# A change to a kernel

A Trainium2 kernel in raw Bass. Each change is traced through the code before it is run; then its result is given, and at the end why.

## The inputs

From the reference program:

~~~python
D_MODEL = 1024
BATCH = 1
SEQ = 512
DEPTH = 2
CHUNK = 128
RET_HEADS = 4
RET_QK_DIM = 128
RET_V_DIM = 256
RET_QK_WIDTH = RET_HEADS * RET_QK_DIM
RET_V_WIDTH = RET_HEADS * RET_V_DIM
GMLP_GROUPS = 4
GMLP_WIDTH = D_MODEL
GMLP_GROUP_DIM = GMLP_WIDTH // GMLP_GROUPS
POOL_WINDOWS = (2, 4, 8, 16)
POOL_GROUPS = 4
POOL_WIDTH = D_MODEL
POOL_GROUP_DIM = POOL_WIDTH // POOL_GROUPS
N_BRANCH = 3
BRANCH_WIDTH = D_MODEL
D_FF = 4 * D_MODEL
N_MOD = 6
ROPE_BASE = 10000.0
EPS = 1e-6
SPLITS = (RET_QK_WIDTH, RET_QK_WIDTH, RET_V_WIDTH, RET_V_WIDTH,
          GMLP_WIDTH, GMLP_WIDTH, POOL_WIDTH, N_BRANCH * D_MODEL)
D_IN = 2 * RET_QK_WIDTH + 2 * RET_V_WIDTH + 2 * GMLP_WIDTH + POOL_WIDTH + N_BRANCH * D_MODEL
N_A_LAYERS = DEPTH // 2
N_B_LAYERS = DEPTH - N_A_LAYERS
A_HEADS = 16
A_HEAD_DIM = D_MODEL // A_HEADS
A_QKV_WIDTH = 3 * A_HEADS * A_HEAD_DIM
Q_BLOCK = 128
B_GROUPS = ((128, 1), (512, 4), (2048, 16))
B_N_GROUPS = len(B_GROUPS)
B_HEADS_PER_GROUP = 8
def setup_inputs(seed=0):
    out = dict(first_inputs(seed))
    for name, value in second_inputs(seed + 1).items():
        if name != "x":
            out[name + "_2"] = value
    return out
def setup_inputs(seed=0):
    import zlib
    import numpy as np
    out = dict(_drawn_inputs(seed))
    spreads = {}
    factors = {'norm1': 4.821,
     'norm2': 3.449,
     'bs_gmlp': 2.72,
     'vnorm_gmlp': 8.0,
     'b_pool': 29.19,
     'kv_norm_g_2': 3.232,
     'ffn_conv_b_2': 2.869}
    for name, (base, spread) in spreads.items():
        noise = np.random.default_rng([zlib.crc32(name.encode()), seed]).standard_normal(out[name].shape)
        drawn = base * np.exp(spread * noise) if base else spread * noise
        out[name] = __import__('jax').numpy.asarray(drawn.astype(out[name].dtype))
    for name, factor in factors.items():
        out[name] = (out[name] * factor).astype(out[name].dtype)
    return out
~~~

## The kernel

This version passes the check below. Parts that the changes do not touch are left out, as marked.

~~~python
from contextlib import ExitStack, contextmanager
import numpy as np
import concourse.bass as bass
from concourse import mybir
F32 = mybir.dt.float32
F32R = mybir.dt.float32r
I32 = mybir.dt.int32
ACT = mybir.ActivationFunctionType
ALU = mybir.AluOpType
AX = mybir.AxisListType
P = 128
S = 512
D = 1024
KT = D // P
TT = S // P
LAYERS = 2
R_HEADS, R_V = 4, 256
# ... lines 18 to 20 left out
EPS = 1e-6
# ... lines 22 to 37 left out
C_ID, C_ONES, C_FOLD, C_CAUSAL, C_EDGE = 0, P, 2 * P, 3 * P, 4 * P
C_FREQ = C_EDGE + 4 * 16
C_SIGN, C_EPS, C_HALFPI = C_FREQ + 1, C_FREQ + 2, C_FREQ + 3
# ... lines 41 to 45 left out
class Count:
    def __init__(self, start=0):
        self.n, self.off = start, None
    def value(self, back=0):
        return self.n - back if self.off is None else self.off + (self.n - back)
    def next(self, k=1):
        self.n += k
        return self.value()
# ... lines 54 to 68 left out
def build(nc, stream, first, xT, cvec, pos, consts, decay, tables, vec1, ws, bs, vec2, wf, outT):
    with ExitStack() as ctx:
        def sb(name, shape, dt=F32):
            return ctx.enter_context(nc.sbuf_tensor(name, shape, dt))
        def sem(name):
            return ctx.enter_context(nc.semaphore(name))
        raw = sb("raw", [P, RING, TILE])
        hi = sb("hi", [P, RING, TILE], F32R)
        lo = sb("lo", [P, RING, TILE], F32R)
        x = sb("x", [P, KT, S])
        with nc.sbuf_tensor("hH", [P, KT, S], F32R) as hH, nc.sbuf_tensor("hL", [P, KT, S], F32R) as hL:
            pass
        hF = sb("hF", [P, 2 * KT * S])
        with nc.sbuf_tensor("yH", [P, KT, S], F32R) as yH, nc.sbuf_tensor("yL", [P, KT, S], F32R) as yL:
            pass
        yF = sb("yF", [P, 2 * KT * S])
        with nc.sbuf_tensor("halved", [P, 3 * KT, S], F32R) as halved:
            pass
        act3 = sb("act3", [P, 3 * KT, S])
        halfB, halfA, halfM = halved[:, KT:2 * KT], halved[:, 0:KT], halved[:, 2 * KT:3 * KT]
        A, B, M = act3[:, 0:KT], act3[:, KT:2 * KT], act3[:, 2 * KT:3 * KT]
        st = sb("st", [P, 4, S])
        with nc.sbuf_tensor("tabR", [P, 4, S], F32R) as tabR:
            pass
        tab = sb("tab", [P, 3072])
        with nc.sbuf_tensor("scrR", [P, 1280], F32R) as scrR:
            pass
        scr = sb("scr", [P, 1280])
        cst = sb("cst", [P, C_ALL])
        v1 = sb("v1", [P, LAYERS * V_ALL])
        v2 = sb("v2", [P, W_ALL])
        mod = sb("mod", [P, N_ADA])
        geff = sb("geff", [P, 8])
# ... lines 102 to 107 stand in the diff
        cosT, sinT = tab[:, 2048:2560], tab[:, 2560:3072]
        dist, tri = tab[:, 2048:3072], tab[:, 2560:3072]
        wsT = scr[:, 0:512].rearrange("p (g t) -> p g t", g=4)
        bsb = scr[:, 512:1024].rearrange("p (g t) -> p g t", g=4)
        ident, fold = cst[:, C_ID:C_ID + P], cst[:, C_FOLD:C_FOLD + 16]
        zT = tab[:, 0:S]
        rows = tab[:, S:2 * S]
        ones, causal = cst[:, C_ONES:C_ONES + P], cst[:, C_CAUSAL:C_CAUSAL + P]
        edge = cst[:, C_EDGE:C_EDGE + 64].rearrange("p (g t) -> p g t", g=4)
        epsc = cst[:, C_EPS:C_EPS + 1]
        Mf = act3[:, 2 * KT:3 * KT].rearrange("p k s -> p (k s)")
        sT = [Mf[:, h * 1280:(h + 1) * 1280] for h in range(2)]
# ... lines 120 to 125 stand in the diff
        edgeA = st[:, 1]
        stF = st[:].rearrange("p a s -> p (a s)")
        at_j = [0, 512, 896, 1152]
        out_A = lambda p: (act3[:, 17], act3[:, 16]) if p % 2 else (yF[:, S:2 * S], tab[:, 2560:3072])
        pv_bank = lambda p, hp: 4 + hp if p == A_HEADS // 2 - 1 else 6 + hp
        def probsA(pair, hp, j):
# ... lines 132 to 136 left out
            return yF[:, 0:S] if j == 0 else stF[:, 768 + at_j[j]:768 + at_j[j] + w]
        def block_A(p, j):
# ... lines 139 to 142 left out
            return yF[:, at:at + 192]
# ... lines 144 to 189 left out
        r_tok = stat[:, 8:12]
        mcol = sb("mcol", [P, 64])
        negc = sb("negc", [P, 64])
# ... lines 193 to 223 left out
        ws_seen = sem("ws_seen")
        ws_in = sem("ws_in")
        trig_arg = sem("trig_arg")
# ... lines 227 to 232 stand in the diff
        rs_full = sem("rs_full")
        summed = sem("summed")
        rooted = sem("rooted")
# ... lines 236 to 242 left out
        score_ready = sem("score_ready")
        o_full = sem("o_full")
        o_normed = sem("o_normed")
# ... lines 246 to 304 left out
        def _(sp):
            freed = Count()
# ... lines 307 to 312 left out
            sp.dma_start(cs[:, 0], cvec).then_inc(c_in, 16)
# ... lines 314 to 334 left out
                sp.wait_ge(out_ready, n + 1)
                sp.dma_start(outT[:, n], act3[:, n]).then_inc(out_done, 16)
            sp.wait_ge(out_done, 16 * KT)
        @block.gpsimd
# ... lines 339 to 345 stand in the diff
                    pool.wait_ge(squared, sq.next())
                    pool.tensor_tensor(A[:, 0], A[:, 0], A[:, k], ALU.add)
                    pool.drain()
                if halved:
                    for k, c, full in ((KT - 2, HALF[0], 1), (KT - 2, HALF[1], 0), (KT - 1, HALF[1], 1)):
                        pool.wait_ge(squared, sq.next(2 if k == KT - 2 and not full else 1))
# ... lines 352 to 355 left out
                else:
                    pool.sem_inc(sq_sum, 1)
                    sq.next(2)
            def sum_all(double=False):
                for k in range(KT):
                    pool.wait_ge(squared, sq.next(2 if double else 1))
# ... lines 362 to 366 left out
                pool.sem_inc(sq_sum, 1)
            sq.next(KT)
            pool.wait_ge(first_rows, 1)
            for k in range(KT):
# ... lines 371 to 373 left out
                if 0 < k <= POOL_RESTS:
                    pool.wait_ge(h_full, k)
                    pool.tensor_tensor(hL[:, k - 1], st[:, (k - 1) % 4], hH[:, k - 1].bitcast(F32), ALU.subtract)
                    pool.drain().then_inc(h_pool, 1)
            for l in range(LAYERS):
                pool.wait_ge(layer_done, layers.next())
                pool.dma_start(scr[:, 0:512], ws[span(l, 1)].rearrange("a p c -> (a p) c")).then_inc(ws_in, 16)
                pool.dma_start(scr[:, 512:1024], bs[span(l, 1)].to_broadcast([P, 512])).then_inc(ws_in, 16)
                pool.wait_ge(ws_in, vecs.next(32))
                pool.sem_inc(ws_seen, 1)
                pool.affine_select(out=wsT, in_=wsT, pattern=[[0, 4], [1, P]], compare_op=ALU.is_ge, fill=0.0,
                                   base=0, channel_multiplier=-1).then_inc(ws_ready, 1)
                for h in range(R_HEADS):
                    pool.wait_ge(osq_ready, osq.next(2))
# ... lines 388 to 393 stand in the diff
                    sum_squares()
                else:
                    sum_all(double=True)
                banks.next(LAYER_BANKS - 16)
            pool.wait_ge(layer_done, 1 + LAYERS)
            pool.dma_start(tri, tables[:, 2 * S:3 * S]).then_inc(tab_in, 16)
            pool.dma_start(wfraw, wf).then_inc(tab_in, 16)
            steps = Count(9)
# ... lines 402 to 407 left out
            pool.wait_ge(y_ready, 56 * LAYERS + 8)
# ... lines 409 to 411 left out
            banks.next(24 + 8 + FFN2_TILES)
            pool.wait_ge(bank_free, banks.next(12))
# ... lines 414 to 417 left out
            pool.wait_ge(bank_free, banks.next(12))
# ... lines 419 to 433 left out
        def _(pe):
            tiles, banks = Count(4), Count()
            h_k, y_k, half_k = Count(), Count(), Count()
            sq, rope, sc, vn, mix = (Count() for _ in range(5))
            qs = Count()
            on, ss, rs, squares, rounded = Count(1), Count(), Count(), Count(), Count()
            pe.sem_inc(tile_done, 4)
            pe.sem_inc(o_full, 1)
# ... lines 442 to 445 left out
            def tile_T(s, aH, aL, ks=KT, ready=None, ada=False):
                pe.wait_ge(lo_ready, tiles.next(5 if ada and s == 3 else 1))
                pe.wait_ge(bank_free, banks.next())
# ... lines 449 to 454 left out
            def first_T(aH, aL, ready, ks=KT, between={}):
                for k in range(ks):
# ... lines 457 to 463 left out
                    for s in range(3):
                        if k == 0:
                            pe.wait_ge(lo_ready, tiles.next())
                            pe.wait_ge(bank_free, banks.next())
# ... lines 468 to 485 left out
            def spread_c():
                for k in range(KT):
                    ins = pe.matmul(pb[:, 6 + k // 4, k % 4 * P:(k % 4 + 1) * P], cs[:, 1, k:k + 1].to_broadcast([P, P]),
                                    ident, start=True, stop=True)
                ins.then_inc(c_spread, 1)
            def tiles_N(groups, aH, aL, ada=False):
                with repeat(pe, groups, {tiles: RING + 4 * ada, banks: RING}):
                    for s in range(RING):
                        pe.wait_ge(lo_ready, tiles.next(5 if ada and s == 3 else 1))
                        for t in range(TT):
                            if s == 0:
                                pe.wait_ge(bank_free, banks.next())
# ... lines 498 to 521 left out
            def spread_rows():
                pe.wait_ge(rs_ready, rs.next())
# ... lines 524 to 526 left out
                ins.then_inc(rs_full, 1)
            def norm_sum(busy=(4, 6, 6)):
# ... lines 529 to 537 left out
                ins.then_inc(summed, 1)
# ... lines 539 to 541 left out
            def first_norm():
# ... lines 543 to 547 left out
                column_sums(4, False, True).then_inc(summed, 1)
# ... lines 549 to 552 left out
            def first_tiles():
                def on(k, w_of, a, first=False, last=False):
# ... lines 555 to 558 left out
                for k in range(KT):
                    pe.wait_ge(h_rounded, rounded.next())
                    if k == 0:
                        pe.wait_ge(hi_ready, 3)
                        pe.wait_ge(bank_free, banks.next(3))
# ... lines 564 to 585 left out
            def half_sums(half):
# ... lines 587 to 592 left out
                ins.then_inc(summed, 1)
            def half_spread(half):
                pe.wait_ge(rs_ready, rs.next())
# ... lines 596 to 599 left out
                ins.then_inc(rs_full, 1)
            def last_tiles_halved(aH, aL):
                for s in (2, 3):
                    pe.wait_ge(lo_ready, tiles.next())
                    pe.wait_ge(bank_free, banks.next())
# ... lines 605 to 608 left out
            def first_tiles_halved(h0):
                for half, c in enumerate(HALF):
                    for k in range(KT):
# ... lines 612 to 617 left out
                        for s in range(3):
                            if half == k == 0:
                                pe.wait_ge(lo_ready, tiles.next())
                                pe.wait_ge(bank_free, banks.next())
# ... lines 622 to 629 left out
            def late_sums(double=False):
                pe.wait_ge(sq_sum, ss.next())
                squares.next(16 if double else 8)
                for n, a in enumerate((A[:, 0], B[:, 0])[0:1 + double]):
                    for t in range(TT):
                        ins = pe.matmul(pb[:, 4, 4 * n + t:4 * n + t + 1], a[:, t * P:(t + 1) * P], ones[:, 0:1],
                                        start=n == 0 and t == 0, stop=n == double and t == TT - 1)
                ins.then_inc(summed, 1)
            def late_spread(double=False):
                pe.wait_ge(rs_ready, rs.next())
                for n, r in enumerate((r_tok, r_first)[0:1 + double]):
                    for t in range(TT):
                        ins = pe.matmul(pb[:, 5 + n, t * P:(t + 1) * P], r[:, t:t + 1].to_broadcast([P, P]), ident,
                                        start=True, stop=True)
                ins.then_inc(rs_full, 1)
            def gated_pairs(ada=False):
                with repeat(pe, 4, {tiles: RING + 4 * ada, banks: RING}):
                    for s in range(RING):
                        if s % 2:
                            tile_T(s, yH, yL, KT, (y_ready, y_k.value()) if s == 1 else None, ada)
# ... lines 650 to 655 left out
            for l in range(LAYERS):
                h0 = h_k.value()
# ... lines 658 to 660 left out
                    tiles_T(4, hH, hL, None)
                else:
                    h_k.next(16)
                    first_tiles_halved(h0)
# ... lines 665 to 671 stand in the diff
                        if j == 0 and h:
                            pe.wait_ge(score_ready, sc.value() + 4 * h)
                        if j == 3:
                            pe.wait_ge(score_ready, sc.value() + 4 * h + 1)
                        pe.matmul(pb[:, score_bank(h, j), 0:S - j * P], A[:, 4 + h, j * P:(j + 1) * P], A[:, h, j * P:S],
                                  start=True, stop=True).then_inc(score_full, 1)
                def weighted(h):
                    pe.wait_ge(score_ready, sc.value() + 4 * h + 4)
                    if h >= 2:
                        pe.wait_ge(osq_ready, sq.value() + 2 * (h - 1))
                    for e in range(2):
                        for j in range(TT):
                            ins = pe.matmul(pb[:, o_bank(h) + e, j * P:S],
                                            v_tok[:, j, h * R_V + e * P:h * R_V + (e + 1) * P],
# ... lines 686 to 702 stand in the diff
                scores(1)
                pe.wait_ge(bank_free, banks.value(-4))
                weighted(0)
                scores(2)
                weighted(1)
# ... lines 708 to 724 stand in the diff
                tiles_T(4, hH, hL, None)
                pe.wait_ge(o_normed, on.value())
                spread_c()
# ... lines 728 to 748 left out
                for g in range(4):
                    pe.wait_ge(lo_ready, tiles.next())
                    pe.wait_ge(bank_free, banks.next(2))
# ... lines 752 to 834 left out
            for g in range(2):
                for s in range(RING):
                    pe.wait_ge(lo_ready, tiles.next())
                    for t in range(TT):
                        if s == 0:
                            pe.wait_ge(bank_free, banks.next())
# ... lines 841 to 894 left out
            pe.wait_ge(bank_free, banks.value(-4))
# ... lines 896 to 914 left out
            def row_item(p, c):
                i, qs = 4 * p + c, slice(c * P, (c + 1) * P)
# ... lines 917 to 970 left out
            for g in range(3):
                for s in range(RING):
                    pe.wait_ge(lo_ready, tiles.next())
                    for t in range(TT):
                        if s == 0:
                            pe.wait_ge(bank_free, banks.next())
# ... lines 977 to 993 left out
            pe.wait_ge(bank_free, banks.value(-4))
# ... lines 995 to 1002 left out
            pe.wait_ge(y_ready, y_k.value() + 3)
            for s in range(2):
                pe.wait_ge(lo_ready, tiles.next())
                pe.wait_ge(bank_free, banks.next(2))
# ... lines 1007 to 1009 left out
            pe.wait_ge(y_ready, y_k.value() + 4)
# ... lines 1011 to 1014 left out
            for s in range(2, RING):
                pe.wait_ge(lo_ready, tiles.next())
                pe.wait_ge(bank_free, banks.next(2))
# ... lines 1018 to 1025 left out
        def _(act):
# ... lines 1027 to 1030 left out
            act.sem_inc(bank_free, 4)
            def tick(s, static=None, ada=False):
# ... lines 1033 to 1040 left out
                act.activation(hi[:, s], raw[:, s], ACT.Copy).then_inc(hi_ready, 1)
# ... lines 1042 to 1048 left out
            def to_st(s, scale=1.0, bias=0.0, func=ACT.Identity, bank=None):
                act.wait_ge(st_free, stf.next())
                b = s if bank is None else bank
                act.activation(st[:, s:s + 1], pb[:, b:b + 1], func, bias=bias, scale=scale).then_inc(bank_free, 1)
# ... lines 1053 to 1084 left out
            def square(k):
                act.activation(act3[:, at(k)], x[:, at(k)], ACT.Square).then_inc(squared, 1)
            def root(a=0, b=4):
                act.wait_ge(summed, sums.next())
                act.activation(stat[:, 8 + a:8 + b], pb[:, 4, a:b], ACT.Sqrt, bias=epsc, scale=1.0 / D).then_inc(rooted, 1)
# ... lines 1090 to 1097 left out
            def to_x_halved(shift, peel=False):
                def square_of(k, c):
                    act.wait_ge(x_added, xa.next())
                    act.activation(A[:, k, c], x[:, k, c], ACT.Square).then_inc(squared, 1)
                def rounded(half, k):
                    c = HALF[half]
                    act.wait_ge(h_scaled, hs.next())
                    act.activation(hH[:, k, c], st[:, k % 4, c], ACT.Identity, bias=shift[:, k:k + 1]).then_inc(h_rounded, 1)
# ... lines 1106 to 1129 left out
            def to_late(dst, gain, double=False, second=None):
                def work(k):
                    act.wait_ge(x_added, xa.next())
                    act.activation(dst[:, k], x[:, k], ACT.Identity, bias=0.0, scale=gain[:, k:k + 1]).then_inc(h_rounded, 1)
                    square(k)
                    if double:
                        act.activation(B[:, k], x[:, k], ACT.Square, scale=v2[:, W_FIN1 + k:W_FIN1 + k + 1]).then_inc(squared, 1)
                    if second is not None:
                        act.activation(yH[:, k], x[:, k], ACT.Identity, bias=0.0, scale=second[:, k:k + 1]
                                       ).then_inc(kv_rounded, 1)
                return work
            def late_tiles(work):
                act.activation(cs[:, 2, 0:1], epsc, ACT.Sqrt)
                tick(0)
                for n in range(KT):
                    done.next()
# ... lines 1146 to 1152 stand in the diff
                if double:
                    act.wait_ge(second_mean, 1)
                    act.activation(r_tok, stat2[:, 4:8], ACT.Sqrt).then_inc(rooted, 1)
                act.wait_ge(rs_full, spreads.next())
                act.activation(rows, pb[:, 5], ACT.Copy).then_inc(r_copied, 1)
            def round_h(shift=None, tick_at=None):
                for k in range(KT):
# ... lines 1160 to 1162 left out
                    act.activation(hH[:, k], st[:, k % 4], ACT.Identity, bias=0.0 if shift is None else shift[:, k:k + 1]
                                   ).then_inc(h_rounded, 1)
            act.wait_ge(c_in, 16)
            act.activation(cs[:, 1], cs[:, 0], ACT.Silu).then_inc(c_act, 1)
# ... lines 1167 to 1171 left out
            act.activation(cs[:, 2, 0:1], epsc, ACT.Sqrt)
            root()
            for s in range(AHEAD):
                split.next()
                act.wait_ge(landed[s], 16)
                act.activation(hi[:, s], raw[:, s], ACT.Copy).then_inc(hi_ready, 1)
# ... lines 1178 to 1180 left out
            act.activation(rows, pb[:, 5], ACT.Copy).then_inc(first_rows, 1)
            for k in range(KT):
                act.wait_ge(xr_ready, k + 1)
                act.wait_ge(mod_ready, k + 1)
                scale, shift = geff[:, k:k + 1], mod[:, k:k + 1]
                act.activation(hH[:, k], A[:, k], ACT.Identity, bias=shift, scale=scale).then_inc(h_rounded, 1)
# ... lines 1187 to 1190 left out
                act.activation(st[:, k % 4], A[:, k], ACT.Identity, bias=shift, scale=scale)
# ... lines 1192 to 1195 left out
            act.drain()
            act.activation(sinT, sinT, ACT.Sin).then_inc(trig, 1)
            act.activation(cosT, cosT, ACT.Sin, scale=-1.0, bias=cst[:, C_HALFPI:C_HALFPI + 1]).then_inc(trig, 1)
            def pairs(ada=False):
# ... lines 1200 to 1206 stand in the diff
                        act.activation(act3[:, at(i * RING + s + first), :], pb[:, s:s + 1], func
                                       ).then_inc(bank_free, 1)
                    return drain
                def drain_tok(first, func):
                    def drain(i, t):
                        act.activation(act3[:, bass.ds(i + first + 2 * t, 1), :], pb[:, t:t + 1], func
                                       ).then_inc(bank_free, 1)
                    return drain
                tiles_T(8, lambda i, s: None, uses_st=False, peel=True)
                tiles_N(2, drain_tok(8, ACT.Copy))
                def head_out(h):
                    for e in range(2):
# ... lines 1219 to 1237 stand in the diff
                tiles_N(2, drain_tok(8, ACT.Gelu_apprx_tanh), ada=True)
                act.wait_ge(v_mean, means.next())
                act.activation(stat[:, 8:12], stat[:, 12:16], ACT.Sqrt).then_inc(rooted, 1)
                tiles_T(8, drain_to(0, ACT.Gelu_apprx_tanh), uses_st=False, ada=True)
                for n in range(KT):
# ... lines 1243 to 1246 left out
                    act.activation(A[:, n], pb[:, s], ACT.Copy).then_inc(bank_free, 1)
                pairs()
                for g in range(4):
                    tick(g)
                    act.wait_ge(tile_done, done.next())
                    for e in range(2):
                        n = 2 * g + e
                        to_st(n % 4, scale=v1[:, span(l * V_ALL + (V_PS + n), 1)], bias=bpps[:, n:n + 1])
# ... lines 1255 to 1261 left out
                if l < LAYERS - 1:
# ... lines 1263 to 1266 left out
            cv, us, pr = Count(), Count(), Count()
            def conv_ffn(layer):
                late_rows()
                first = 0
                for j, n in enumerate(SLABS):
# ... lines 1272 to 1277 left out
                    for i in range(2 * n):
# ... lines 1279 to 1288 left out
                        act.activation(A[:, s], st[:, s], ACT.Identity, scale=w, bias=b).then_inc(c_ready, 1)
                        if i % 2 == 0 and m:
                            act.wait_ge(product, pr.next())
                            act.activation(midH[:, m - 1], A[:, 2 * (m - 1) % RING], ACT.Copy).then_inc(product_hi, 1)
# ... lines 1293 to 1298 left out
            def split_hi(first):
                for n in range(8):
# ... lines 1301 to 1305 left out
                    act.activation(halved[:, first + n], st[:, s], ACT.Copy).then_inc(qk_hi, 1)
            split_hi(0)
            act.wait_ge(f_full, 1)
            act.activation(zT[0:32], pb[0:32, 4], ACT.Copy).then_inc(zT_ready, 1)
# ... lines 1310 to 1314 left out
            act.activation(lf[:, 3], lf[:, 2], ACT.Ln, bias=1.0).then_inc(e_ready, 1)
# ... lines 1316 to 1334 left out
            for a in (0, 64):
                act.activation(mRow[a:a + 16], pb[0:16, 7], ACT.Copy, scale=-1.0).then_inc(max_row, 1)
            def exps_A(p):
                for n, (j, hp) in enumerate(A_BLOCKS):
# ... lines 1339 to 1342 left out
                    act.activation(probsA(p, hp, j), pb[:, a_bank(hp, j), a_col(j):a_col(j) + S - j * P], ACT.Exp,
                                   bias=negc[:, h:h + 1]).then_inc(sT_exp, 1)
            def values_out_A(p):
# ... lines 1346 to 1349 left out
                for hp in range(2):
                    a = slice(hp * 64, hp * 64 + 64)
                    b = slice(64 - hp * 64, P - hp * 64)
                    act.activation(l[a], pb[b, pv_bank(p, hp)], ACT.Copy).then_inc(pv_out, 1)
                    act.activation(o[a], pb[a, pv_bank(p, hp)], ACT.Copy).then_inc(pv_out, 1)
# ... lines 1355 to 1365 left out
            def max_rows():
                act.wait_ge(b_max, 1)
                for a in (0, 64):
                    act.activation(cRow[a:a + 8], pb[0:8, 6], ACT.Copy, scale=-1.0).then_inc(b_max_row, 1)
                    act.activation(mRow[a:a + 8].rearrange("p (r b) -> p r b", r=4), by_residue(pb[0:8, 6]), ACT.Copy,
                                   scale=-1.0).then_inc(b_max_row, 1)
# ... lines 1372 to 1402 left out
            def values_out_B(p):
# ... lines 1404 to 1406 left out
                for hp in range(2):
                    a, b = slice(hp * 64, hp * 64 + 64), slice(64 - hp * 64, P - hp * 64)
                    act.wait_ge(b_pv_full, 8 * p + 7 + hp)
                    act.activation(l[a], pb[b, 4 + 2 * (p % 2) + hp], ACT.Copy).then_inc(b_pv_out, 1)
                    act.activation(o[a], pb[a, 4 + 2 * (p % 2) + hp], ACT.Copy).then_inc(b_pv_out, 1)
# ... lines 1412 to 1429 left out
        def _(dve):
# ... lines 1431 to 1458 left out
            rf = Count()
# ... lines 1460 to 1506 left out
            roots = Count()
            def newton(bank, y, v, t, scale):
                dve.wait_ge(rooted, roots.next())
                if scale is None:
                    v = bank
                else:
                    dve.tensor_scalar(v, bank, scale, EPS, ALU.mult, ALU.add)
                dve.reciprocal(y, y)
                dve.drain()
                dve.scalar_tensor_tensor(t, y, -0.5, y, ALU.mult, ALU.mult)
                dve.drain()
                dve.tensor_tensor(t, t, v, ALU.mult)
                dve.drain()
                dve.scalar_tensor_tensor(y, t, 1.5, y, ALU.add, ALU.mult)
                dve.drain()
# ... lines 1522 to 1541 left out
            def late_rest(k, dH, dL, gain):
                dve.wait_ge(h_rounded, hr.next())
                dve.scalar_tensor_tensor(dL[:, k], x[:, k], gain[:, k:k + 1], dH[:, k].bitcast(F32), ALU.mult,
                                         ALU.subtract).then_inc(h_ready, 1)
            def kv_rest(k):
                g = W_KV + k
                dve.wait_ge(kv_rounded, kvs.next())
                dve.scalar_tensor_tensor(yL[:, k], x[:, k], v2[:, g:g + 1], yH[:, k].bitcast(F32), ALU.mult,
                                         ALU.subtract).then_inc(y_ready, 1)
# ... lines 1551 to 1566 left out
            def rstd():
                newton(pb[:, 4, 0:4], stat[:, 8:12], stat[:, 12:16], stat[:, 4:8], 1.0 / D)
                dve.sem_inc(rs_ready, 1)
            def add_halved(gate, gain, shift, peel=False):
# ... lines 1571 to 1573 left out
                def rstd_of(half):
                    a, b = 2 * half, 2 * half + 2
                    newton(pb[:, 4, a:b], stat[:, 8 + a:8 + b], stat[:, 12 + a:12 + b], stat[:, 4 + a:4 + b], 1.0 / D)
                    dve.sem_inc(rs_ready, 1)
# ... lines 1578 to 1581 left out
                def rest(half, k):
                    c = HALF[half]
                    dve.wait_ge(h_rounded, hr.next())
                    dve.scalar_tensor_tensor(hL[:, k, c], st[:, k % 4, c], shift[:, k:k + 1], hH[:, k, c].bitcast(F32),
                                             ALU.add, ALU.subtract).then_inc(h_ready, 1)
# ... lines 1587 to 1601 left out
                dve.wait_ge(rs_full, rf.next())
# ... lines 1603 to 1615 left out
                dve.wait_ge(rs_full, rf.next())
# ... lines 1617 to 1637 left out
            dve.sem_inc(mix_free, 2)
# ... lines 1639 to 1658 left out
            dve.sem_inc(layer_done, 1)
# ... lines 1660 to 1666 left out
            dve.sem_inc(half_squares, 1)
# ... lines 1668 to 1670 left out
            dve.sem_inc(half_squares, 1)
            gain, bias = v1[:, V_N1:V_N1 + 8], v1[:, V_ADA:V_ADA + 16]
# ... lines 1673 to 1686 left out
            def first_remainder(s):
                dve.wait_ge(hi_ready, split.next())
                dve.tensor_tensor(lo[:, s], raw[:, s], hi[:, s].bitcast(F32), ALU.subtract).then_inc(lo_ready, 1)
# ... lines 1690 to 1694 left out
            dve.wait_ge(rs_full, rf.next())
# ... lines 1696 to 1698 left out
            for k in range(1, KT):
# ... lines 1700 to 1702 left out
                if k in FIRST_ON_PE:
                    i = FIRST_ON_PE.index(k)
                    dve.wait_ge(shift_full, i + 1)
                    dve.tensor_tensor(mod[:, k:k + 1], pb[:, SHIFT_BANK[i], 0:1], bias[:, k:k + 1], ALU.add)
# ... lines 1707 to 1715 left out
            for k in range(POOL_RESTS, KT):
                if k < last:
                    dve.wait_ge(h_full, k + 1)
                else:
                    dve.drain()
# ... lines 1721 to 1726 stand in the diff
            dve.tensor_tensor(bpps[:], v1[:, V_BP:V_BP + 8], v1[:, V_PS:V_PS + 8], ALU.mult)
            dve.wait_ge(trig, 2)
            dve.tensor_scalar(sinT, sinT, cst[:, C_SIGN:C_SIGN + 1], None, ALU.mult)
            dve.drain()
            sc, mixed = Count(), Count()
# ... lines 1732 to 1759 left out
            for l in range(LAYERS):
# ... lines 1761 to 1776 left out
                def decayed(h):
                    for j in range(TT):
                        w = S - j * P
                        dve.wait_ge(score_full, sc.next())
# ... lines 1781 to 1793 stand in the diff
                tiles_N(1)
                decayed(1)
                decayed(2)
                decayed(3)
# ... lines 1798 to 1802 left out
                def y_ret(i, s):
# ... lines 1804 to 1807 left out
                    halves(st[:, s:s + 1], yH[:, n], yL[:, n])
                    dve.sem_inc(st_free, 1)
                tiles_T(8, y_ret)
                dve.wait_ge(c_spread, l + 2)
                dve.sem_inc(c_seen, 1)
                pairs(True, ada=16)
                tiles_N(2, ada=32)
                dve.wait_ge(bank_free, drained.value())
                for t in range(TT):
                    vt = act3[:, 8 + 2 * t:10 + 2 * t].rearrange("p a s -> p (a s)")
                    dve.tensor_tensor_reduce(yF[:, 0:1024], vt, vt, 1.0, 0.0, ALU.mult, ALU.add,
                                             stat[:, 8 + t:9 + t])
                    dve.drain()
                dve.tensor_scalar(stat[:, 12:16], stat[:, 8:12], 1.0 / D, EPS, ALU.mult, ALU.add)
                dve.drain().then_inc(v_mean, 1)
                y, v, t = stat[:, 8:12], stat[:, 12:16], stat[:, 4:8]
                dve.wait_ge(rooted, roots.next())
# ... lines 1825 to 1832 left out
                for t in range(TT):
                    vt = act3[:, 8 + 2 * t:10 + 2 * t].rearrange("p a s -> p (a s)")
                    dve.tensor_scalar(vt, vt, stat[:, 8 + t:9 + t], None, ALU.mult).then_inc(v_normed, 1)
                tiles_T(8, None, ada=40)
                add_bias(l, 16, 48)
                dve.wait_ge(bank_free, drained.value())
# ... lines 1839 to 1877 left out
                for g in range(4):
                    tick(g, width=TILE if g else S)
                    done.next()
                    for e in range(2):
# ... lines 1882 to 1884 left out
                        dve.sem_inc(st_free, 1)
                def last_branch(i, s):
                    if s % 2:
# ... lines 1888 to 1896 left out
                        dve.sem_inc(st_free, 2)
# ... lines 1898 to 1901 left out
                def hidden(i, s):
# ... lines 1903 to 1907 left out
                        dve.sem_inc(st_free, 1)
# ... lines 1909 to 1912 left out
                if l < LAYERS - 1:
                    first_vectors(l + 1)
                    add_halved(40, geff, mod[:, 0:8])
                    dve.sem_inc(layer_done, 1)
                else:
# ... lines 1918 to 1920 left out
                    dve.sem_inc(layer_done, 1)
# ... lines 1922 to 2060 left out
            for n in range(24):
                s, scale = n % RING, 0.125 if n < 12 else 1.0
# ... lines 2063 to 2258 left out
~~~

## The check

Each version is built for the chip and then run in the instruction-level simulator with its race detector on. The run must end, and the outputs must be finite and agree with the reference within bounds. A version can fail by a data race, a semaphore race, a deadlock, NaN or inf, wrong values, a read of memory that it has not written, or a refusal by the build. The simulator fills memory that was never written with NaN and refuses most reads of bytes that still belong to an earlier tile. The race detector takes semaphore waits and drains, with what follows from them, as order. Queue order serves between TensorE's matmuls and transposes, except in the row-tile case below; on another engine it does not order a compute instruction's write after an earlier compute instruction's read, whatever the distance. It also counts as data races, when nothing orders them, two engines on one PSUM bank and 32-partition quadrant, reads included; two matmuls from different row tiles of one tiling mode into one bank and quadrant; and two Pool instructions in which different Q7 cores both read or both write the same 16 partitions, the cores being counted from each operand's start partition. A wait on an engine's compute instruction covers its earlier compute instructions. Most reads of SBUF or PSUM bytes last written under another tensor's name are refused, padding included.

## Change 1, to the kernel above

~~~diff
--- before.py
+++ after.py
@@ -102,6 +102,7 @@
         bpps = sb("bpps", [P, 8])
         cs = sb("cs", [P, 3, 8])
         idR = sb("idR", [P, P], F32R)
+        onesR = sb("onesR", [P, 1], F32R)
         stat = sb("stat", [P, 16])
         pb = ctx.enter_context(nc.psum_tensor("pb", [P, 8, S], F32))
         dec = tab[:, 0:2048].rearrange("p (h s) -> p h s", h=R_HEADS)
@@ -120,6 +121,11 @@
         rT = Mf[:, 2560:3072]
         sT_at = [0, 512, 896, 1152]
         Osq = [yF[:, h * 2 * S:(h + 1) * 2 * S] for h in range(2)]
+        r_head = lambda h: yF[:, (4 + h % 2) * S:(5 + h % 2) * S]
+        rr_head = lambda h: yF[:, (6 + h % 2) * S:(7 + h % 2) * S]
+        sqH = lambda h: yL[:, h % 2]
+        sqL = lambda h: yL[:, 2 + h % 2]
+        mean_bank = lambda h: (0, 1, 6, 7)[h]
         lower, upper = slice(0, 64), slice(64, P)
         KaL = halved[:, 2 * KT:3 * KT]
         cRow, mRow = scrR[:, 0:S], scrR[:, S:2 * S]
@@ -227,6 +233,8 @@
         trig = sem("trig")
         osq_ready = sem("osq_ready")
         osq_added = sem("osq_added")
+        osq_rounded = sem("osq_rounded")
+        osq_split = sem("osq_split")
         squared = sem("squared")
         sq_sum = sem("sq_sum")
         rs_ready = sem("rs_ready")
@@ -339,7 +347,7 @@
         def _(pool):
             pool.dma_start(v1[:], vec1).then_inc(vec1_in, 16)
             pool.dma_start(v2[:], vec2).then_inc(vec_in, 16)
-            banks, layers, vecs, sq, osq = Count(4), Count(), Count(), Count(), Count()
+            banks, layers, vecs, sq, osq, osr = Count(4), Count(), Count(), Count(), Count(), Count()
             def sum_squares(halved=True):
                 pool.wait_ge(squared, sq.next())
                 for k in range(1, KT - 2):
@@ -388,6 +396,9 @@
                     o = Osq[h % 2]
                     pool.tensor_tensor(o[:, 0:S], o[:, 0:S], o[:, S:2 * S], ALU.add)
                     pool.drain().then_inc(osq_added, 1)
+                    pool.wait_ge(osq_rounded, osr.next())
+                    pool.tensor_tensor(sqL(h), o[:, 0:S], sqH(h).bitcast(F32), ALU.subtract)
+                    pool.drain().then_inc(osq_split, 1)
                 banks.next(16)
                 sum_squares()
                 if l < LAYERS - 1:
@@ -665,7 +676,6 @@
                     tiles_T(4, hH, hL, None)
                 v_tok = act3[:, KT:2 * KT].rearrange("p (j a) s -> p j (a s)", j=TT)
                 o_bank = lambda h: 2 + 2 * (h % 2)
-                sum_bank = lambda h: 0 if h < 2 else 6
                 def scores(h):
                     pe.wait_ge(rope_ready, rope.value() + 5 + h)
                     for j in range(TT):
@@ -686,17 +696,12 @@
                                             sT[h % 2][:, sT_at[j]:sT_at[j] + S - j * P], start=j == 0, stop=j == TT - 1)
                         ins.then_inc(o_full, 1)
                 def square_sum(h):
-                    pe.wait_ge(osq_added, qs.next())
-                    for t in range(TT):
-                        ins = pe.matmul(pb[:, sum_bank(h), t:t + 1], Osq[h % 2][:, t * P:(t + 1) * P], ones[:, 0:1],
-                                        start=True, stop=True)
-                    ins.then_inc(summed, 1)
-                def spread_r(h):
-                    pe.wait_ge(rs_ready, rs.next())
-                    for t in range(TT):
-                        ins = pe.matmul(pb[:, sum_bank(h) + 1, t * P:(t + 1) * P],
-                                        stat[:, 8 + t:9 + t].to_broadcast([P, P]), ident, start=True, stop=True)
-                    ins.then_inc(rs_full, 1)
+                    pe.wait_ge(osq_split, qs.next())
+                    if h == 1:
+                        pe.wait_ge(score_ready, sc.value() + 4 * 3 + 3)
+                    pe.matmul(pb[:, mean_bank(h)], onesR[:].to_broadcast([P, P]), sqH(h), start=True, stop=False)
+                    pe.matmul(pb[:, mean_bank(h)], onesR[:].to_broadcast([P, P]), sqL(h), start=False, stop=True
+                              ).then_inc(summed, 1)
                 tiles_N(1, hH, hL)
                 scores(0)
                 tiles_N(1, hH, hL)
@@ -708,17 +713,14 @@
                 square_sum(0)
                 scores(3)
                 weighted(2)
-                spread_r(0)
                 square_sum(1)
                 weighted(3)
-                spread_r(1)
                 square_sum(2)
+                pe.wait_ge(o_normed, on.value() + 2)
                 tile_T(0, hH, hL)
-                spread_r(2)
                 square_sum(3)
                 pe.wait_ge(o_normed, on.value() + 4)
                 tile_T(1, hH, hL)
-                spread_r(3)
                 tile_T(2, hH, hL)
                 tile_T(3, hH, hL)
                 on.next(8), rope.next(8), sc.next(16), sq.next(8)
@@ -1146,7 +1148,7 @@
                     if n + 1 < KT:
                         tick((n + 1) % RING)
                     work(n)
-            spreads = Count(8 * LAYERS - 1)
+            spreads = Count(4 * LAYERS - 1)
             def late_rows(double=False):
                 tick(0)
                 root()
@@ -1200,7 +1202,7 @@
                 def drain(i, s):
                     to_st(s, func=ACT.Identity if s % 2 else ACT.Sigmoid)
                 tiles_T(16, drain, ada=ada)
-            of, means = Count(1), Count()
+            of, means, oa = Count(1), Count(), Count()
             for l in range(LAYERS):
                 def drain_to(first, func):
                     def drain(i, s):
@@ -1219,19 +1221,30 @@
                         o = pb[:, 2 + 2 * (h % 2) + e]
                         act.wait_ge(o_full, of.next())
                         act.activation(A[:, h + 4 * e], o, ACT.Copy)
-                        act.activation(Osq[h % 2][:, e * S:(e + 1) * S], o, ACT.Square).then_inc(osq_ready, 1)
+                        act.activation(Osq[h % 2][:, e * S:(e + 1) * S], o, ACT.Square, scale=R_V ** -0.5
+                                       ).then_inc(osq_ready, 1)
                 def root_of(h):
                     act.wait_ge(summed, sums.next())
-                    act.activation(stat[:, 8:12], pb[:, 0 if h < 2 else 6, 0:4], ACT.Sqrt, bias=epsc,
-                                   scale=1.0 / R_V).then_inc(rooted, 1)
-                act.activation(cs[:, 2, 0:1], epsc, ACT.Sqrt)
+                    if h >= 2:
+                        act.wait_ge(o_normed, 1 + 8 * l + 2 * (h - 1))
+                    act.activation(r_head(h), pb[:, mean_bank(h)], ACT.Abs_reciprocal_sqrt, bias=epsc)
+                    act.drain()
+                    act.activation(rr_head(h), r_head(h), ACT.Square).then_inc(rooted, 1)
+                def rounded_sum(h):
+                    act.wait_ge(osq_added, oa.next())
+                    act.activation(sqH(h), Osq[h % 2][:, 0:S], ACT.Copy).then_inc(osq_rounded, 1)
+                act.activation(cs[:, 2, 0:1], epsc, ACT.Abs_reciprocal_sqrt)
                 head_out(0)
+                rounded_sum(0)
                 head_out(1)
                 root_of(0)
+                rounded_sum(1)
                 head_out(2)
                 root_of(1)
+                rounded_sum(2)
                 head_out(3)
                 root_of(2)
+                rounded_sum(3)
                 root_of(3)
                 tiles_T(8, lambda i, s: to_st(s, func=ACT.Silu))
                 pairs(True)
@@ -1721,6 +1734,7 @@
                     dve.wait_ge(h_rounded, KT)
                 dve.tensor_tensor(hL[:, k], st[:, k % 4], hH[:, k].bitcast(F32), ALU.subtract).then_inc(h_ready, 1)
             dve.wait_ge(setup_in, 16)
+            dve.tensor_copy(onesR[:], ones[:, 0:1])
             dve.wait_ge(vec_in, 16)
             tick(0)
             hr.next(KT)
@@ -1781,13 +1795,16 @@
                         dve.tensor_tensor(sT[h % 2][:, sT_at[j]:sT_at[j] + w], pb[:, score_bank(h, j), 0:w], dec[:, h, 0:w],
                                           ALU.mult).then_inc(score_ready, 1)
                 def head_rstd(h):
-                    newton(pb[:, 0 if h < 2 else 6, 0:4], stat[:, 8:12], stat[:, 12:16], stat[:, 4:8], 1.0 / R_V)
-                    dve.sem_inc(rs_ready, 1)
+                    r, rr = r_head(h), rr_head(h)
+                    dve.wait_ge(rooted, roots.next())
+                    dve.scalar_tensor_tensor(rr, pb[:, mean_bank(h)], EPS, rr, ALU.add, ALU.mult)
+                    dve.drain()
+                    dve.scalar_tensor_tensor(rr, rr, -3.0, r, ALU.add, ALU.mult)
+                    dve.drain()
                 def head_normed(h):
-                    dve.wait_ge(rs_full, rf.next())
                     for e in range(2):
                         o = A[:, h + 4 * e]
-                        dve.tensor_tensor(o, o, pb[:, 1 if h < 2 else 7], ALU.mult).then_inc(o_normed, 1)
+                        dve.scalar_tensor_tensor(o, o, -0.5, rr_head(h), ALU.mult, ALU.mult).then_inc(o_normed, 1)
                 tiles_N(1)
                 dve.wait_ge(dec_in, 16)
                 decayed(0)
~~~

### Trace

**Step 1. Hunks in order.**
- New `onesR` [P,1] F32R.
- New views: `r_head` on yF blocks 4 and 5 (of S columns), `rr_head` on blocks 6 and 7, `sqH` on yL[:,0..1], `sqL` on yL[:,2..3], and `mean_bank` = 0, 1, 6, 7.
- New semaphores `osq_rounded` and `osq_split`.
- Pool: after `osq_added`, it waits `osq_rounded`, writes `sqL`, and increments `osq_split`.
- PE: `square_sum` becomes two F32R matmuls over a whole bank. `spread_r` is removed. A wait for `o_normed` +2 comes before `tile_T(0)`.
- ACT: `spreads` starts at 4·LAYERS−1. `Osq` is scaled. `root_of` uses Abs_reciprocal_sqrt and then Square. `rounded_sum` is new.
- DVE: copy into `onesR`, a new Newton step in `head_rstd`, and `head_normed` without `rs_full`.

**Step 2. Layout and names.** The yF tensor has 2·8·512 = 8192 floats. It is created after yH and yL were released, so yH appears to be columns 0–4095 and yL 4096–8191. Osq is 0–2047, r is 2048–3071, rr is 3072–4095, sqH is 4096–5119 and sqL is 5120–6143, all disjoint. sqH is written by ACT under yL and read by Pool and PE under yL. sqL is likewise under yL. r and rr are written and read under yF. Each view is fully written before its first read, so no name is crossed.

**Step 3. onesR.** `dve.tensor_copy(onesR[:], ones[:, 0:1])` follows `setup_in`. ACT read `epsc` in the same cst much earlier, and DVE has waited on ACT since. PE reads it after waiting on `score_ready`, a later DVE increment, which covers the copy. The growth is one small tensor; the total cannot be formed because TILE and others are left out.

**Step 4. Arithmetic.** Square with scale 256^-0.5 = 1/16 gives o²/256. Pool adds the two halves. The ones matmul sums 128 partitions and puts the mean m on all 128 output partitions. High plus low F32R parts restore the precision, with start on the first and stop on the second. r ≈ 1/sqrt(m+eps) and rr = r². DVE forms (m+EPS)·r², then (that−3)·r, then o·(−0.5)·that = o·0.5·r·(3−v·r²). This is Newton's step with the right sign. The Trainium skill's ScalarE page warns of accuracy for Rsqrt and Reciprocal; this function is not named there, and the step corrects a moderate error.

**Step 5. Counters.** `rs_full` lost four increments per layer: 15−8 = 7 = 4·2−1. `rf.next()` left `head_normed`, `rs.next()` left PE, and `rs_ready` left `head_rstd`, four per layer each. `summed` and `rooted` stay one per head. `osq_split`, `osq_rounded` and `osq_added` each grow by four per layer, matched by `qs`, `osr` and `oa`.

**Step 6. Is there a cycle?** Head 0: ACT `head_out(0)`, then Pool add, then ACT `rounded_sum(0)`, then Pool subtract, then PE `square_sum(0)` after `weighted(1)`. ACT `head_out(1)` needs only `weighted(1)`. `root_of(0)` needs `square_sum(0)`. `rounded_sum(1)` precedes `head_out(2)`; PE issues `weighted(2)` before `square_sum(1)`. ACT `root_of(1)` needs `square_sum(1)`, ahead of `weighted(3)`; `head_out(3)` comes later. `rounded_sum(2)` precedes `head_out(3)`, so `square_sum(2)` can run. PE then waits for `o_normed` 1+2 = 3, which is head 0; DVE can reach it after `decayed(3)` and `rooted` 0. `root_of(2)` waits for the same 3, `root_of(3)` for 5. `rounded_sum(3)` needs neither `tile_T(1)` nor anything later. The wait for tile 0's `lo_ready` stood before `square_sum(3)` already, when ACT's `root_of(3)` likewise depended on that sum. The order closes. In layer 1 the values become 11 and 13, as `on` advanced by 8.

**Step 7. Slot reuse, h=2 over h=0.** `rounded_sum(2)` overwrites sqH(0): ACT has taken `summed` of heads 0 and 1, and PE took `osq_split` from Pool before reading, so both readers are done. Pool's sqL(2) follows `osq_rounded` of head 2, which follows those. `head_out(2)` overwrites Osq[0] after `weighted(2)`, which PE issues after waiting on `osq_split` 0. `head_out(3)` does the same through `weighted(3)` after `square_sum(1)`. r and rr are covered by `act.wait_ge(o_normed, 1 + 8 * l + 2 * (h - 1))`: 3 for h=2, 5 for h=3, each the second increment of head h−2. Inside `root_of` the drain separates r's write from its read, and DVE drains after each of its two steps.

**Step 8. Later overwrites by y_ret.** It writes yH and yL, including rr(3) at yH[:,7]. PE and Pool reads of sqH and sqL end before `summed` 3, then `rooted` 3, which DVE has waited for. DVE's own last read of rr is in `head_normed(3)`; what lies between is in lines 1798 to 1802 and 1804 to 1807, left out. `y_ret` has to read the normed A that DVE wrote, which itself calls for a wait or an explicit drain ahead of that read. The new access adds no earlier write than that.

**Step 9. Banks 0, 6, 7.** `square_sum(0)` uses bank 0, as the old sum did at the same place; the v tiles were drained by `banks.value(-4)`. ACT reads it, then DVE after `rooted`. `tile_T(0)` writes bank 0 after `o_normed` 3, past DVE's read. `tile_T(1)` writes bank 1 after 5, past head 1's read. Banks 6 and 7 are written after `weighted(3)`, which waited for all 16 scores. `spread_c` reuses them after `o_normed` 9.

The removed `spread_r(3)` wait also stood before `tile_T(2)`, whose bank 2 holds head 2's output. `square_sum(3)` waits for `osq_split` of head 3, which follows ACT's `head_out(3)`, so that read is over.

**Step 10. Bank 1.** The old write to bank 1 waited for `rs_ready`, after all of `decayed(3)`. The new `square_sum(1)` waits for `score_ready` sc+15, three of head 3's four blocks. Can block j=3 sit in bank 1? `score_bank` is left out. Bank 0 held the old sum and banks 2–5 hold outputs, so head 3 seems to use 1, 6 and 7. `scores` issues j=3 after `score_ready` 4h+1, so it reuses j=0's bank. Bank 1 is then safe if it serves j=1 or j=2, for which 15 is enough; the printed lines do not show otherwise.

**Step 11. Operands.** F32R stationary and moving operands are both F32R, and 512 columns fit one bank. A [P,1] broadcast as stationary is already used in fp32. Each DVE instruction has one PSUM input. Pool touches only SBUF. Its two instructions per head start at partition 0 and are separated by a drain.

**Step 12. Weighing.** No failure follows from the printed lines. The riskiest access is `square_sum(1)` into bank 1 against DVE's read of head 3's scores, closed by `pe.wait_ge(score_ready, sc.value() + 4 * 3 + 3)` provided j=3 shares j=0's bank elsewhere. The forecast is a pass, with a bank 1 race as the main remaining doubt.

Verdict before the run: it passes the check (chance of passing: 77 in 100).

### Result

The version passed the check. It also gave the right result on a Trainium2 chip.

## Why change 1 passed

A near version produced NaN or inf:

~~~text
NonfiniteError: dt.float32@x_set:[[4096, 128], [1, 512]]_acted has 97 nonfinite elements, 0.14801025390625%
~~~

From that version to this one (the hunks that bear on the fault; 11 others are left out):

~~~diff
--- before.py
+++ after.py
@@ -1220,17 +1222,28 @@
                         act.wait_ge(o_full, of.next())
                         act.activation(A[:, h + 4 * e], o, ACT.Copy)
-                        act.activation(Osq[h % 2][:, e * S:(e + 1) * S], o, ACT.Square).then_inc(osq_ready, 1)
+                        act.activation(Osq[h % 2][:, e * S:(e + 1) * S], o, ACT.Square, scale=R_V ** -0.5
+                                       ).then_inc(osq_ready, 1)
                 def root_of(h):
                     act.wait_ge(summed, sums.next())
-                    act.activation(stat[:, 8:12], pb[:, 0 if h < 2 else 6, 0:4], ACT.Abs_reciprocal_sqrt, bias=epsc,
-                                   scale=1.0 / R_V).then_inc(rooted, 1)
-                act.activation(cs[:, 2, 0:1], epsc, ACT.Sqrt)
+                    if h >= 2:
+                        act.wait_ge(o_normed, 1 + 8 * l + 2 * (h - 1))
+                    act.activation(r_head(h), pb[:, mean_bank(h)], ACT.Abs_reciprocal_sqrt, bias=epsc)
+                    act.drain()
+                    act.activation(rr_head(h), r_head(h), ACT.Square).then_inc(rooted, 1)
+                def rounded_sum(h):
+                    act.wait_ge(osq_added, oa.next())
+                    act.activation(sqH(h), Osq[h % 2][:, 0:S], ACT.Copy).then_inc(osq_rounded, 1)
+                act.activation(cs[:, 2, 0:1], epsc, ACT.Abs_reciprocal_sqrt)
                 head_out(0)
+                rounded_sum(0)
                 head_out(1)
                 root_of(0)
+                rounded_sum(1)
                 head_out(2)
                 root_of(1)
+                rounded_sum(2)
                 head_out(3)
                 root_of(2)
+                rounded_sum(3)
                 root_of(3)
                 tiles_T(8, lambda i, s: to_st(s, func=ACT.Silu))
@@ -1782,11 +1796,14 @@
                                           ALU.mult).then_inc(score_ready, 1)
                 def head_rstd(h):
-                    newton(pb[:, 0 if h < 2 else 6, 0:4], stat[:, 8:12], stat[:, 12:16], stat[:, 4:8], 1.0 / R_V)
-                    dve.sem_inc(rs_ready, 1)
+                    r, rr = r_head(h), rr_head(h)
+                    dve.wait_ge(rooted, roots.next())
+                    dve.scalar_tensor_tensor(rr, pb[:, mean_bank(h)], EPS, rr, ALU.add, ALU.mult)
+                    dve.drain()
+                    dve.scalar_tensor_tensor(rr, rr, -3.0, r, ALU.add, ALU.mult)
+                    dve.drain()
                 def head_normed(h):
-                    dve.wait_ge(rs_full, rf.next())
                     for e in range(2):
                         o = A[:, h + 4 * e]
-                        dve.tensor_tensor(o, o, pb[:, 1 if h < 2 else 7], ALU.mult).then_inc(o_normed, 1)
+                        dve.scalar_tensor_tensor(o, o, -0.5, rr_head(h), ALU.mult, ALU.mult).then_inc(o_normed, 1)
                 tiles_N(1)
                 dve.wait_ge(dec_in, 16)
~~~

The change could most easily break where the activation's seed meets the code that refines it. `newton` first inverts its seed with `dve.reciprocal(y, y)`, so it expects a square root there. The near version's `root_of` put `ACT.Abs_reciprocal_sqrt` into `stat[:, 8:12]` and left `head_rstd` calling `newton`. The reciprocal turned about 1/sqrt(v) back into about sqrt(v), and the step then gave sqrt(v)·(1.5 − 0.5·v²). This rule comes from the code. That factor is no normalisation and grows fast for large v.

The message reports 97 nonfinite elements (97/65536 = 0.148%) in an `x_set..._acted` tensor. It names no instruction. Oversized retention outputs reaching `x`, and overflowing in an activation on it such as a square, are the likely path.

The passing version changes the consumer with the producer. `dve.scalar_tensor_tensor(rr, rr, -3.0, r, ALU.add, ALU.mult)` uses `r` directly, with no reciprocal. With `rr` = r², the step before it forms (m + EPS)·r², and `head_normed` multiplies by −0.5. The result is o·0.5·r·(3 − v·r²), the correct Newton step. The mean is scaled in advance by `scale=R_V ** -0.5`, so v is m + EPS on both engines. `newton` stays for callers such as `rstd`, whose seed `root` still writes with `ACT.Sqrt`.

The trace in hindsight. The forecast was right. Step 4 decided it: it worked the seed, the factor −3 and the factor −0.5 through to 0.5·r·(3 − v·r²), which is the relation the near version broke.

Step 11 is false in "Each DVE instruction has one PSUM input": only the first new `scalar_tensor_tensor` reads PSUM; the second, `head_normed` and the `onesR` copy read none. The operands remain legal.

Step 10 rests on `score_bank`, left out, and guesses that head 3 uses banks 1, 6 and 7; the clean run settles the bank 1 doubt for the checker. Step 8 rests on left-out lines for the wait or drain ahead of `y_ret`'s overwrite. Step 12 named bank 1 as riskiest, not the seed.

To carry over. When a change swaps the function that seeds a Newton step, here a square root for a reciprocal square root, work the consumer's first operation and final formula by hand with the new seed.
